# A change to a kernel

A Trainium2 kernel in Tile. Each change is traced through the code before it is run; then its result is given, and at the end why.

## The inputs

From the reference program:

~~~python
D_MODEL = 1024
BATCH = 1
SEQ = 256
DEPTH = 1
GRID_W = 64
N_MEM = 256
EPS = 1e-6
ATT_HEADS = 8
ATT_KV_HEADS = 2
ATT_HEAD_DIM = 64
ATT_WIDTH = ATT_HEADS * ATT_HEAD_DIM
KV_WIDTH = ATT_KV_HEADS * ATT_HEAD_DIM
ROPE_THETA = 10000.0
Q_BLOCK = 128
SGU_GROUPS = 4
SGU_WIDTH = 512
SGU_GROUP_CH = SGU_WIDTH // SGU_GROUPS
SGU_CHUNK = 128
IN_COLS = ATT_WIDTH + 2 * KV_WIDTH + 2 * SGU_WIDTH + 2 * D_MODEL
X_HEADS = 4
X_HEAD_DIM = 128
X_WIDTH = X_HEADS * X_HEAD_DIM
N_GROUPS = 4
EXPERTS_PER_GROUP = 4
N_EXPERTS = N_GROUPS * EXPERTS_PER_GROUP
TOP_K = 2
D_EXPERT = 512
DEPTH_2 = 2
N_MIXERS = 4
HEADS_PER_GROUP = 4
GROUP_WIDTH = D_MODEL // N_MIXERS
HD = GROUP_WIDTH // HEADS_PER_GROUP
MIX_WIDTH = N_MIXERS * GROUP_WIDTH
NSA_HEADS = HEADS_PER_GROUP
NSA_CMP_LEN = 32
NSA_CMP_STRIDE = 16
NSA_CMP_HIDDEN = 4 * HD
NSA_SEL_LEN = 64
NSA_TOPK = 16
NSA_WINDOW = 512
DIFF_HEADS = HEADS_PER_GROUP
DIFF_QK_DIM = HD // 2
DIFF_V_DIM = HD
GLA_HEADS = HEADS_PER_GROUP
HG_DK = HD
def setup_inputs(seed=0):
    out = dict(first_inputs(seed))
    for name, value in second_inputs(seed + 1).items():
        if name != "x":
            out[name + "_2"] = value
    return out
def setup_inputs(seed=0):
    import zlib
    import numpy as np
    out = dict(_drawn_inputs(seed))
    spreads = {}
    factors = {'nsa_qk_gain_2': 3.591,
     'diff_qk_gain_2': 3.562,
     'gla_norm_2': 2.947,
     'hgrn_norm_2': 3.634,
     'ple_norm_2': 19.249,
     'diff_lambda_2': 2.776,
     'diff_norm_2': 4.055}
    for name, (base, spread) in spreads.items():
        noise = np.random.default_rng([zlib.crc32(name.encode()), seed]).standard_normal(out[name].shape)
        drawn = base * np.exp(spread * noise) if base else spread * noise
        out[name] = __import__('jax').numpy.asarray(drawn.astype(out[name].dtype))
    for name, factor in factors.items():
        out[name] = (out[name] * factor).astype(out[name].dtype)
    return out
~~~

## The kernel

This version passes the check below. Parts that the changes do not touch are left out, as marked.

~~~python
# ... lines 1 to 5 stand in the diff
from concourse import mybir
from concourse._compat import with_exitstack
F32 = mybir.dt.float32
F32R = mybir.dt.float32r
I32 = mybir.dt.int32
U32 = mybir.dt.uint32
AF = mybir.ActivationFunctionType
# ... lines 13 to 15 left out
S = 256
# ... lines 17 to 27 left out
def _constants():
# ... lines 29 to 31 left out
    c["ident"] = np.eye(128, dtype=f)
    c["fold"] = np.eye(64, dtype=f)[r % 64]
# ... lines 34 to 51 left out
    sg = np.stack([-ss, ss], -1).reshape(S, 64)
    c["sin"] = sg.reshape(2, 128, 64).transpose(1, 0, 2).reshape(128, 128)
# ... lines 54 to 81 left out
def _layout(i):
# ... lines 83 to 105 left out
    gu = np.stack([i["w_gate"][0], i["w_up"][0]], 1).reshape(16, 2, 2, 4, 128, 512)
    a["w_gu1"] = gu.transpose(0, 1, 2, 4, 3, 5)
    a["w_d1"] = i["w_down"][0].reshape(16, 4, 128, 2, 512).transpose(0, 3, 2, 1, 4)
# ... lines 109 to 134 left out
    gu = np.stack([i["moe_w_gate_2"][0], i["moe_w_up_2"][0]], 1).reshape(8, 2, 2, 4, 128, 7, 512)
    a["w_gu2"] = gu.transpose(0, 5, 1, 2, 4, 3, 6)
    a["w_d2"] = i["moe_w_down_2"][0].reshape(8, 7, 2, 2, 128, D).transpose(0, 1, 2, 4, 3, 5)
    a["lb"] = i["hgrn_lb_logits_2"].reshape(1, 512)
    return {k: np.ascontiguousarray(v) for k, v in a.items()}
class _Prog:
    def __init__(self, ctx, tc, io, dump):
        self.tc, self.nc, self.io, self.dump_to = tc, tc.nc, io, dump
# ... lines 143 to 149 stand in the diff
        self.psC = pool("psC", 2, space=PSUM)
        self.consts = self.cp.tile([128, _CW], F32, name="consts")
        nc.sync.dma_start(self.consts, io["consts"])
# ... lines 153 to 168 stand in the diff
        return self.consts[:, o:o + w]
    def dump(self, name, ap):
        if self.dump_to and name in self.dump_to:
            self.nc.sync.dma_start(self.io["dump_" + name], ap)
    def t8(self, name, dt=F32):
        return self.sp.tile([128, 2048], dt, name=name, tag="t8", bufs=self.counts["t8"])
    def t4(self, name, shape, dt=F32):
        return self.tn("t4", name, shape, dt)
    def tn(self, tag, name, shape, dt=F32):
        return self.sp.tile(shape, dt, name=name, tag=tag, bufs=self.counts[tag])
    def bank(self, pool, name):
# ... lines 180 to 186 stand in the diff
        nc = self.nc
        wh = self.hlp.tile([128, 2048], F32R, name="wh")
        wl = self.hlp.tile([128, 2048], F32R, name="wl")
        nc.scalar.copy(wh[:, :cols], w[:, :cols])
        nc.vector.tensor_tensor(wl[:, :cols], w[:, :cols], wh[:, :cols].bitcast(F32), op=ALU.subtract)
        return wh, wl
    def weights(self, ap, kt):
        w = self.load(ap.rearrange("p k c -> p (k c)"))
        return tuple(t.rearrange("p (k c) -> p k c", k=kt) for t in self.split(w))
    def mm3(self, out, lhs, rhs, first, last):
        nc = self.nc
        nc.tensor.matmul(out, lhs[0], rhs[1], start=first, stop=False)
        nc.tensor.matmul(out, lhs[1], rhs[0], start=False, stop=False)
        nc.tensor.matmul(out, lhs[0], rhs[0], start=False, stop=last)
    def proj_t(self, out, w, m, xt, kt):
        for k in range(kt):
            self.mm3(out, [t[:, k, m * 128:(m + 1) * 128] for t in w], [t[:, k, :] for t in xt], k == 0, k == kt - 1)
    def proj(self, out, w, xt, t, kt):
        for k in range(kt):
            self.mm3(out, [a[:, k, t * 128:(t + 1) * 128] for a in xt], [a[:, k, :] for a in w], k == 0, k == kt - 1)
# ... lines 207 to 221 left out
    def rms_scale(self, x):
# ... lines 223 to 228 left out
        xs = self.t8("xs").rearrange("p (t d) -> p t d", t=2)
# ... lines 230 to 232 left out
    def split_evac(self, hi, lo, src, scale=None):
        nc = self.nc
        if scale is None:
            nc.scalar.copy(hi, src)
            nc.vector.tensor_tensor(lo, src, hi.bitcast(F32), op=ALU.subtract)
        else:
            nc.scalar.activation(hi, src, AF.Identity, scale=scale)
            nc.vector.scalar_tensor_tensor(lo, src, scale, hi.bitcast(F32), op0=ALU.mult, op1=ALU.subtract)
    def transposed(self, xs, gain, pool=None):
        nc = self.nc
        hi = self.t8("xth", F32R).rearrange("p (k t) -> p k t", k=8)
        lo = self.t8("xtl", F32R).rearrange("p (k t) -> p k t", k=8)
        pool = pool or self.psC
        for k2 in range(4):
            ps = self.bank(pool, "ps_tr").rearrange("p (k t) -> p k t", k=2)
            for k in range(2):
                for t in range(2):
                    nc.tensor.transpose(ps[:, k, t * 128:(t + 1) * 128],
                                        xs[:, t, (2 * k2 + k) * 128:(2 * k2 + k + 1) * 128], self.ident)
            for k in range(2):
                kk = 2 * k2 + k
                self.split_evac(hi[:, kk], lo[:, kk], ps[:, k], gain[:, kk:kk + 1])
# ... lines 255 to 257 left out
    def mixer1(self):
        nc, io = self.nc, self.io
        rows = self.t8("rows1")
# ... lines 261 to 268 left out
        for g in range(2):
            w = self.weights(w_in[g], 8)
            ps = self.bank(self.psA, "ps_u").rearrange("p (m t) -> p m t", m=2)
# ... lines 272 to 274 left out
        for g in range(2):
            w = self.weights(w_in[2 + g], 8)
            ps = self.bank(self.psA, "ps_v").rearrange("p (t c) -> p t c", t=2)
# ... lines 278 to 282 left out
        for g in range(3):
            w = self.weights(w_in[4 + g], 8)
            ps = self.bank(self.psA, "ps_q").rearrange("p (t c) -> p t c", t=2)
# ... lines 286 to 295 left out
        for t in range(2):
            st = self.sp.tile([128, 6], F32, name="bnst")
# ... lines 298 to 305 left out
        for n, g in (("q", "g_q"), ("k", "g_k")):
            gr = row(g)
            ct = self.sp.tile([128, 2, 64], F32, name="cos_" + n, bufs=1)
            st = self.sp.tile([128, 2, 64], F32, name="sin_" + n, bufs=1)
# ... lines 310 to 324 left out
        for t in range(2):
            sq = self.sp.tile([128, 10, 64], F32, name="sq")
            for n, h0, h1 in (("q", 0, 8), ("k", 8, 10)):
                ct, st = tab[n]
# ... lines 329 to 339 left out
        ps = self.bank(self.psC, "ps_k").rearrange("p (k t) -> p k t", k=2)
# ... lines 341 to 351 left out
        o_h = self.t4("o_h", [128, 4, 256], F32R)
        o_l = self.t4("o_l", [128, 4, 256], F32R)
# ... lines 354 to 393 left out
        for g in range(2):
            wa = self.weights(io["w_att"][g], 4)
            ws = self.weights(io["w_sgu"][g], 4)
            for m in range(4):
# ... lines 398 to 405 left out
                nc.vector.scalar_tensor_tensor(m_l[:, mm], tmp[:, 0], 0.5, m_h[:, mm].bitcast(F32),
                                               op0=ALU.mult, op1=ALU.subtract)
        for g in range(4):
            w = self.weights(io["w_out"][g], 8)
            ps = self.bank(self.psA, "ps_r").rearrange("p (t c) -> p t c", t=2)
# ... lines 411 to 415 left out
    def attend(self, sc, kts, scale):
# ... lines 417 to 429 left out
        ps = self.bank(self.psB, "ps_p").rearrange("p (k t) -> p k t", k=2)
        for t in range(2):
            for k in range(kts):
                nc.tensor.transpose(ps[:, k, t * 128:(t + 1) * 128], pr[:, t, k * 128:(k + 1) * 128], self.ident)
        p_t = self.sp.tile([128, 2, 256], F32, name="p_t", bufs=3)
        nc.scalar.copy(p_t, ps)
        return p_t
    def cross_kv(self):
        nc, io = self.nc, self.io
        mem = self.t8("mem").rearrange("p (t d) -> p t d", t=2)
# ... lines 440 to 443 left out
        for g in range(2):
            w = self.weights(io["w_ckv"][g], 8)
            ps = self.bank(self.psA, "ps_ck").rearrange("p (m t) -> p m t", m=2)
            for m in range(2):
                self.proj_t(ps[:, m], w, m, mt, 8)
            nc.scalar.copy(self.ck_t[:, 2 * g:2 * g + 2], ps)
        for g in range(2):
            w = self.weights(io["w_ckv"][2 + g], 8)
            ps = self.bank(self.psA, "ps_cv").rearrange("p (t c) -> p t c", t=2)
            for t in range(2):
                self.proj(ps[:, t], w, mt, t, 8)
            nc.scalar.copy(self.cv[:, :, g * 256:(g + 1) * 256], ps)
    def cross(self):
        nc, io = self.nc, self.io
        xt = self.transposed(self.rms_scale(self.x), self.gcols[:, 1])
        q_t = self.t4("q_t", [128, 4, 256])
        for g in range(2):
            w = self.weights(io["w_cq"][g], 8)
            ps = self.bank(self.psA, "ps_cq").rearrange("p (m t) -> p m t", m=2)
            for m in range(2):
                self.proj_t(ps[:, m], w, m, xt, 8)
            nc.scalar.copy(q_t[:, 2 * g:2 * g + 2], ps)
        o_h = self.t4("o_h", [128, 4, 256], F32R)
        o_l = self.t4("o_l", [128, 4, 256], F32R)
        for h in range(4):
            sc = self.bank(self.psB, "ps_s").rearrange("p (t k) -> p t k", t=2)
# ... lines 470 to 472 left out
            ps_o = self.bank(self.psC, "ps_o")
            for kt in range(2):
                nc.tensor.matmul(ps_o[:, :256], self.cv[:, kt, h * 128:(h + 1) * 128], p_t[:, kt], start=kt == 0, stop=kt == 1)
            self.split_evac(o_h[:, h], o_l[:, h], ps_o[:, :256])
        for g in range(2):
            w = self.weights(io["w_co"][g], 4)
            for t in range(2):
                ps = self.bank(self.psA, "ps_co")
                self.proj(ps, w, (o_h, o_l), t, 4)
# ... lines 482 to 484 left out
    def logits(self, xs, gain, w_r, n):
# ... lines 486 to 488 left out
        xt = self.sp.tile([128, 8, 256], F32, name="x_t", tag="t8", bufs=self.counts["t8"])
        for k2 in range(4):
            ps = self.bank(self.psC, "ps_tr").rearrange("p (k t) -> p k t", k=2)
            for k in range(2):
                for t in range(2):
                    nc.tensor.transpose(ps[:, k, t * 128:(t + 1) * 128],
                                        xs[:, t, (2 * k2 + k) * 128:(2 * k2 + k + 1) * 128], self.ident)
            nc.scalar.activation(xt[:, 2 * k2], ps[:, 0], AF.Identity, scale=gain[:, 2 * k2:2 * k2 + 1])
            nc.vector.tensor_scalar(xt[:, 2 * k2 + 1], ps[:, 1], gain[:, 2 * k2 + 1:2 * k2 + 2], None, op0=ALU.mult)
        ps = self.bank(self.psC, "ps_lg")[:, :2 * n].rearrange("p (t n) -> p t n", t=2)
        for t in range(2):
            for k in range(8):
                nc.tensor.matmul(ps[:, t], xt[:, k, t * 128:(t + 1) * 128], wr[:, k], start=k == 0, stop=k == 7)
# ... lines 502 to 507 stand in the diff
        oh = self.small(name + "_oh", 2, n)
        nc.vector.tensor_reduce(m, v, axis=AX.X, op=ALU.max)
        nc.vector.tensor_tensor(oh, v, m[:, :, None].to_broadcast([128, 2, n]), op=ALU.is_equal)
        nc.vector.tensor_tensor(oh, oh, tie[:, None, :].to_broadcast([128, 2, n]), op=ALU.mult)
        nc.vector.tensor_reduce(km, oh, axis=AX.X, op=ALU.max)
        nc.vector.tensor_tensor(oh, oh, km[:, :, None].to_broadcast([128, 2, n]), op=ALU.is_equal)
        return m, oh
    def top2(self, v, n, tie):
# ... lines 516 to 521 left out
        nc.vector.tensor_tensor(ex, m2, m1, op=ALU.subtract)
# ... lines 523 to 532 left out
    def ranks(self, mask, n):
        nc = self.nc
        ps = self.bank(self.psC, "ps_rk")[:, :2 * n].rearrange("p (t n) -> p t n", t=2)
# ... lines 536 to 541 left out
    def split_rows(self, xs):
# ... lines 543 to 545 left out
        for t in range(2):
            nc.scalar.copy(h[:, t], xs[:, t])
            nc.vector.tensor_tensor(l[:, t], xs[:, t], h[:, t].bitcast(F32), op=ALU.subtract)
        return h, l
    def overflow_flag(self, mask, n, rows):
        nc = self.nc
        ps = self.bank(self.psC, "ps_ct")[:, :n]
# ... lines 553 to 555 left out
        nc.vector.tensor_reduce(m, ps, axis=AX.X, op=ALU.max)
# ... lines 557 to 559 left out
    def overflow(self, flag, parts, gain, comb, rk, n, rows, nf, gu, down):
        nc, tc = self.nc, self.tc
        over = self.small("over", 2, n)
        nc.vector.scalar_tensor_tensor(over, rk, rows - 1000.5, comb, op0=ALU.is_gt, op1=ALU.mult)
        some = nc.values_load(flag[0:1, 0:1])
        with tc.If(some > 0):
            idr = self.sp.tile([128, 128], F32R, name="idr", bufs=1)
            nc.vector.tensor_copy(idr, self.ident)
            xt = self.sp.tile([128, 8, 256], F32, name="xo", tag="t8", bufs=self.counts["t8"])
            for k in range(8):
                ps = self.bank(self.psC, "ps_xo")[:, :256]
                for t in range(2):
                    for h in range(2):
                        nc.tensor.matmul(ps[:, t * 128:(t + 1) * 128], parts[h][:, t, k * 128:(k + 1) * 128], idr,
                                         start=h == 0, stop=h == 1)
                nc.scalar.activation(xt[:, k], ps, AF.Identity, scale=gain[:, k:k + 1])
            ov = nc.dram_tensor(f"over{n}", (n, 128, 2), F32, kind="Internal").ap()
            for t in range(2):
                nc.sync.dma_start(ov[:, :, t].rearrange("n p -> p n"), over[:, t])
            with tc.For_i(0, n, 1) as e:
                oc = self.sp.tile([128, 2], F32, name="oc")
                nc.sync.dma_start(oc, ov[bass.ds(e, 1)].rearrange("o p t -> (o p) t"))
                y = [self.bank(self.psA, "ps_oy") for _ in range(4)]
# ... lines 583 to 588 stand in the diff
                            for k in range(8):
# ... lines 590 to 596 stand in the diff
                        nc.vector.tensor_tensor(ht[:, sl], ht[:, sl], acc[1][m], op=ALU.mult)
                    for c in range(2):
                        w = self.load(down(e, f, c))
                        for q, k, h, r in self.down_parts(w, nf, c):
                            for t in range(2):
                                nc.tensor.matmul(y[2 * t + h], ht[:, k, t * 128:(t + 1) * 128], r,
                                                 start=f == 0 and k == 0, stop=f == nf - 1 and k == 3)
                for t in range(2):
                    for c in range(2):
                        xo = self.x[:, t, c * 512:(c + 1) * 512]
                        nc.vector.scalar_tensor_tensor(xo, y[2 * t + c], oc[:, t:t + 1], xo, op0=ALU.mult, op1=ALU.add)
# ... lines 608 to 611 left out
    def moe1(self):
        nc, io = self.nc, self.io
        gain = self.gcols[:, 3]
# ... lines 615 to 617 left out
        ps = self.logits(xs, gain, io["w_r1"], 20)
        lg = self.small("lg", 2, 20)
        nc.vector.tensor_tensor(lg, ps, br[:, None, :].to_broadcast([128, 2, 20]), op=ALU.add)
        parts = self.split_rows(xs)
        gm, sel = self.first_max("grp", lg[:, :, :4], 4, self.c("tie4"))
        ge, gv = self.small("ge", 2, 4), self.small("gv", 2)
        nc.vector.tensor_tensor(ge, lg[:, :, :4], gm[:, :, None].to_broadcast([128, 2, 4]), op=ALU.subtract)
# ... lines 625 to 631 left out
        es = self.small("es", 2, 4)
        nc.vector.tensor_reduce(es, full.rearrange("p t g e -> p t e g"), axis=AX.X, op=ALU.add)
        w4, m4 = self.top2(es, 4, self.c("tie4"))
        nc.vector.tensor_tensor(w4, w4, gv[:, :, None].to_broadcast([128, 2, 4]), op=ALU.mult)
        comb, mask = self.small("comb", 2, 16), self.small("mask", 2, 16)
        for o, a in ((comb, w4), (mask, m4)):
            nc.vector.tensor_tensor(o.rearrange("p t (g e) -> p t g e", g=4), a[:, :, None, :].to_broadcast(sh), selb,
                                    op=ALU.mult)
        rk = self.ranks(mask, 16)
        flag = self.overflow_flag(mask, 16, 64)
# ... lines 642 to 704 stand in the diff
                nc.vector.tensor_tensor(xs, xs, y[2 * t + c], op=ALU.add)
        self.overflow(flag, parts, gain, comb, rk, 16, 64, 1,
                      lambda e, f, a, c: io["w_gu1"][bass.ds(e, 1), a, c].rearrange("o p k c -> (o p) (k c)"),
                      lambda e, f, c: io["w_d1"][bass.ds(e, 1), c].rearrange("o p k c -> (o p) (k c)"))
        self.dump("x3", self.x)
    def final_norm1(self):
        nc = self.nc
        g = self.t8("g_final")
# ... lines 713 to 726 left out
    def mixer2(self, l):
        nc, io = self.nc, self.io
# ... lines 729 to 741 left out
        def rows_of(g, name):
            w = self.weights(w_in[g], 8)
            ps = self.bank(self.psA, name).rearrange("p (t c) -> p t c", t=2)
# ... lines 745 to 747 left out
        def cols_of(g, name):
            w = self.weights(w_in[g], 8)
            ps = self.bank(self.psA, name).rearrange("p (m t) -> p m t", m=2)
# ... lines 751 to 754 left out
        ps = rows_of(0, "ps_rf")
        nc.scalar.copy(zz[:, :, :256], ps)
        w = tuple(a[:, :1248].rearrange("p (k c) -> p k c", k=8)
                  for a in self.split(self.load(io[f"w_sm_{l}"].rearrange("p k c -> p (k c)"), 1248), 1248))
        ps = self.bank(self.psA, "ps_sm").rearrange("p (m t) -> p m t", m=2)
        self.proj_t(ps[:, 0], w, 0, xt, 8)
        for k in range(8):
            self.mm3(ps[:28, 1], [a[:, k, 128:156] for a in w], [a[:, k, :] for a in xt], k == 0, k == 7)
        k2 = self.tn("t2", "k2", [128, 2, 256])
        for j in range(2):
            nc.vector.tensor_copy(k2[:64, j], ps[64 * j:64 * j + 64, 0])
            nc.scalar.copy(k2[64:, j, :255], ps[64 * j:64 * j + 64, 0, 1:])
        sm = self.sp.tile([28, 256], F32, name="sm", bufs=1)
        nc.vector.tensor_copy(sm, ps[:28, 1])
        ps = self.bank(self.psC, "ps_y")
# ... lines 770 to 772 left out
        ps2 = self.bank(self.psC, "ps_ng")
        for t in range(2):
            nc.tensor.transpose(ps2[:, t * 32:t * 32 + 28], sm[:, t * 128:(t + 1) * 128], self.ident[:28, :28])
# ... lines 776 to 786 left out
        if l == 1:
# ... lines 788 to 791 left out
            nc.vector.tensor_tensor(lbt, lbt, lbm[:, 0, None, :].to_broadcast([128, 2, 256]), op=ALU.subtract)
# ... lines 793 to 797 left out
            nc.vector.tensor_tensor(lbm[:, 0], lbm[:, 0], lbt[:, 0], op=ALU.subtract)
# ... lines 799 to 816 left out
        ps = cols_of(1, "ps_gqk")
        nc.scalar.mul(qt[:, 2], ps[:, 0], 32 ** -0.5)
        nc.scalar.copy(kt[:, 2], ps[:, 1])
        ps = cols_of(2, "ps_rq")
        nc.scalar.copy(qt[:, :2], ps)
        ps = self.bank(self.psC, "ps_kh").rearrange("p (c t) -> p c t", c=2)
# ... lines 823 to 835 left out
        ps = rows_of(3, "ps_nq")
        nc.scalar.copy(qn[:, :, :256], ps)
        ps = rows_of(4, "ps_nk")
# ... lines 839 to 865 left out
        ps = turned(lambda c, t: qn[:, t, c * 128:(c + 1) * 128], "ps_nqt")
        nc.scalar.activation(q_t, ps, AF.Identity, scale=gc[:, 0:1])
        ps = turned(lambda c, t: kk[:, t, c].rearrange("p a d -> p (a d)"), "ps_nkt")
# ... lines 869 to 989 left out
        nc, io = self.nc, self.io
        ps = self.bank(self.psC, "ps_ch")[:15].rearrange("p (j c) -> p j c", j=2)
# ... lines 992 to 1007 left out
        nc.scalar.activation(hid, ps, AF.Tanh, scale=0.5)
        nc.vector.scalar_tensor_tensor(hid, hid, 1.0, ps, op0=ALU.add, op1=ALU.mult)
        ps = self.bank(self.psC, "ps_cht")[:, :64].rearrange("p (j c n) -> p j c n", j=2, c=2)
# ... lines 1011 to 1019 left out
        ps = self.bank(self.psC, "ps_cc")
# ... lines 1021 to 1032 left out
        ps = self.bank(self.psC, "ps_kct")
# ... lines 1034 to 1066 left out
        ps = self.bank(self.psC, "ps_pc")
# ... lines 1068 to 1113 left out
    def diff(self, l, q_t, k_t, dv, lam, oall):
# ... lines 1115 to 1127 left out
        for h in range(4):
# ... lines 1129 to 1131 left out
            for c in range(2):
                g = 2 * h + c
                u, r = g // 4, slice(32 * (g % 4), 32 * (g % 4) + 32)
                sc = self.bank(self.psB, "ps_ds")
# ... lines 1136 to 1141 left out
                for t in range(2):
                    sl = slice(t * 128, t * 128 + 128 * (t + 1))
# ... lines 1144 to 1147 left out
                prs.append(pr)
            nc.vector.reciprocal(sm, sm)
            nc.vector.tensor_scalar(sm[:, 2:], sm[:, 2:], nlam, None, op0=ALU.mult)
            for t in range(2):
                sl = slice(t * 128, t * 128 + 128 * (t + 1))
# ... lines 1153 to 1155 left out
            ps = self.bank(self.psB, "ps_dp").rearrange("p (n t) -> p n t", n=4)
            for n in range(3):
                nc.tensor.transpose(ps[:, n], prs[0][:, n * 128:(n + 1) * 128], self.ident)
            pt = self.sp.tile([128, 3, 128], F32, name="dpt", tag="pt")
            nc.any.tensor_copy(pt, ps[:, :3])
            vs = slice(h * 64, h * 64 + 64)
            nc.tensor.matmul(ps_o[:, 0, h], pt[:, 0], dv[:, 0, vs], start=True, stop=True)
            nc.tensor.matmul(ps_o[:, 1, h], pt[:, 1], dv[:, 0, vs], start=True, stop=False)
            nc.tensor.matmul(ps_o[:, 1, h], pt[:, 2], dv[:, 1, vs], start=False, stop=True)
        nc.scalar.copy(oall[:, :, :256], ps_o.rearrange("p t h d -> p t (h d)"))
    def ple_rows(self, l):
        nc, io = self.nc, self.io
# ... lines 1168 to 1171 left out
        nc.scalar.copy(ph, p)
        nc.vector.tensor_tensor(pl, p, ph.bitcast(F32), op=ALU.subtract)
        pp = self.sp.tile([128, 2, D], F32, name="pp", bufs=1)
        w = self.weights(io[f"w_pp_{l}"], 2)
        for t in range(2):
            for c in range(2):
                ps = self.bank(self.psB, "ps_pp")
                for k in range(2):
                    self.mm3(ps, [a[:, k, t * 128:(t + 1) * 128] for a in (ph, pl)],
                             [a[:, k, c * 512:(c + 1) * 512] for a in w], k == 0, k == 1)
                nc.scalar.copy(pp[:, t, c * 512:(c + 1) * 512], ps)
        return pp
    def ple(self, l, pp):
        nc, io = self.nc, self.io
        xt = self.transposed(self.rms_scale(self.x), self.gcols[:, 6 + 3 * l])
        for g in range(4):
            w = self.weights(io[f"w_ple_{l}"][g], 8)
            ps = self.bank(self.psA, "ps_pl").rearrange("p (t c) -> p t c", t=2)
            for t in range(2):
                self.proj(ps[:, t], w, xt, t, 8)
            sl = slice(g * 256, (g + 1) * 256)
# ... lines 1193 to 1197 left out
    def ffn(self):
        nc, io = self.nc, self.io
        xt = self.transposed(self.rms_scale(self.x), self.gcols[:, 5])
        y = [self.bank(self.psA, "ps_fy") for _ in range(4)]
        for j in range(14):
            wg = self.weights(io["w_fg"][j], 8)
            wu = self.weights(io["w_fu"][j], 8)
            hh = self.sp.tile([128, 2, 256], F32R, name="ffh")
            hl = self.sp.tile([128, 2, 256], F32R, name="ffl")
            for m in range(2):
                ps = self.bank(self.psB, "ps_fg").rearrange("p (a t) -> p a t", a=2)
                self.proj_t(ps[:, 0], wg, m, xt, 8)
                self.proj_t(ps[:, 1], wu, m, xt, 8)
                sg = self.sp.tile([128, 256], F32, name="ffs")
                nc.scalar.activation(sg, ps[:, 0], AF.Silu)
                nc.vector.tensor_tensor(sg, sg, ps[:, 1], op=ALU.mult)
                nc.scalar.copy(hh[:, m], sg)
                nc.vector.tensor_tensor(hl[:, m], sg, hh[:, m].bitcast(F32), op=ALU.subtract)
            wd = self.weights(io["w_fd"][j], 2)
            for k in range(2):
                for t in range(2):
                    for c in range(2):
                        self.mm3(y[2 * t + c], [a[:, k, t * 128:(t + 1) * 128] for a in (hh, hl)],
# ... lines 1221 to 1226 left out
    def moe2(self):
        nc, io = self.nc, self.io
        gain = self.gcols[:, 8]
        xs = self.rms_scale(self.x)
        ps = self.logits(xs, gain, io["w_r2"], 8)
        lg = self.small("lg", 2, 8)
        nc.vector.tensor_copy(lg, ps)
        parts = self.split_rows(xs)
# ... lines 1235 to 1293 stand in the diff
        self.dump("h1b", self.x)
@with_exitstack
def tile_two_blocks(ctx, tc, io, out, dump=None, start=None):
    p = _Prog(ctx, tc, io, dump)
    mix2 = dict(t8=5, t4=3, t3=7, t2=6)
    def block1():
        with p.phase("mix1", 3, t8=5, t4=8):
# ... lines 1301 to 1303 left out
        with p.phase("moe1", 3, t8=2):
            p.moe1()
    def layer0():
        with p.phase("mix2_0", 2, **mix2):
            if not start:
                p.final_norm1()
            p.mixer2(0)
        with p.phase("ffn", 4, t8=3):
            p.ffn()
            p.ple(0, p.ple_rows(0))
# ... lines 1314 to 1320 stand in the diff
    for f in (block1, layer0, layer1):
        if not start or f.__name__ == start:
            f()
    p.nc.sync.dma_start(out, p.x)
def kernel(**inputs):
    import concourse.bacc as _bacc
    import concourse.tile as _tile
    from concourse.bass_utils import run_bass_kernel_spmd as _run
    nc = _bacc.Bacc("TRN2", target_bir_lowering=False, num_devices=1)
    arrays, io = {}, {}
    for name, a in _layout({k: np.asarray(v) for k, v in inputs.items()}).items():
# ... lines 1332 to 1338 stand in the diff
~~~

## The check

Each version is built for the chip and then run in the instruction-level simulator with its race detector on. The run must end, and the outputs must be finite and agree with the reference within bounds. A version can fail by a data race, a semaphore race, a deadlock, NaN or inf, wrong values, a read of memory that it has not written, or a refusal by the build. The simulator fills memory that was never written with NaN and refuses most reads of bytes that still belong to an earlier tile. Tile gives a tile its slot at its first write; tiles of one tag take their slots in the order in which the code first writes them, while other ready work may be reordered; a deadlock over slots is found when the kernel is built. The race detector takes semaphore waits and drains, with what follows from them, as order. Queue order serves between TensorE's matmuls and transposes, except in the row-tile case below; on another engine it does not order a compute instruction's write after an earlier compute instruction's read, whatever the distance. It also counts as data races, when nothing orders them, two engines on one PSUM bank and 32-partition quadrant, reads included; two matmuls from different row tiles of one tiling mode into one bank and quadrant; and two Pool instructions in which different Q7 cores both read or both write the same 16 partitions, the cores being counted from each operand's start partition. A wait on an engine's compute instruction covers its earlier compute instructions. Most reads of SBUF or PSUM bytes last written under another tensor's name are refused, padding included.

## Change 1, to the kernel above

~~~diff
--- before.py
+++ after.py
@@ -1,5 +1,6 @@
 import math
 from contextlib import ExitStack, contextmanager
+from functools import partial
 import numpy as np
 import concourse.bass as bass
 import concourse.tile as tile
@@ -143,7 +144,8 @@
         nc = tc.nc
         pool = lambda name, bufs, **k: ctx.enter_context(tc.tile_pool(name=name, bufs=bufs, **k))
         self.cp = pool("cp", 1)
-        self.rawp = pool("raw", 4)
+        self.raws = [pool("raw", 4)] * 4
+        self.turn_of = 0
         self.sp = None
         self.psA = pool("psA", 4, space=PSUM)
         self.psB = pool("psB", 2, space=PSUM)
@@ -153,16 +155,24 @@
         self.ident = self.c("ident")
         self.x = self.cp.tile([128, 2, D], F32, name="xres")
         nc.sync.dma_start(self.x, io["x"])
+        self.side = []
         self.gcols = self.cp.tile([128, 10, 8], F32, name="gcols")
         nc.sync.dma_start(self.gcols, io["gcols"].rearrange("p (n k) -> p n k", k=8))
         self.neghalf = self.cp.tile([128, 8], F32, name="neghalf")
         nc.vector.memset(self.neghalf, -0.5)
         self.junk = self.cp.tile([128, D], mybir.dt.bfloat16, name="junk")
     @contextmanager
-    def phase(self, name, hl, **counts):
+    def phase(self, name, hl, raw=0, **counts):
         self.counts = counts
-        with self.tc.tile_pool(name=name + "_w", bufs=hl) as self.hlp, self.tc.tile_pool(name=name, bufs=2) as self.sp:
+        with ExitStack() as ctx:
+            pool = lambda n, bufs: ctx.enter_context(self.tc.tile_pool(name=name + n, bufs=bufs))
+            self.hlp, self.sp = pool("_w", hl), pool("", 2)
+            first = self.raws
+            if raw:
+                self.raws = first + [pool("_r", raw)] * raw
+            self.turn_of = 0
             yield
+            self.raws = first
         self.sp = None
     def c(self, name):
         o, w = _COFF[name]
@@ -180,7 +190,8 @@
         return pool.tile([128, 512], F32, name=name, tag=pool.name)
     def load(self, ap, cols=2048):
         nc = self.nc
-        w = self.rawp.tile([128, 2048], F32, name="raw")
+        w = self.raws[self.turn_of % len(self.raws)].tile([128, 2048], F32, name="raw")
+        self.turn_of += 1
         nc.sync.dma_start(w[:, :cols], ap)
         return w
     def split(self, w, cols=2048):
@@ -502,6 +513,10 @@
         return ps
     def small(self, name, *shape):
         return self.sp.tile([128, *shape], F32, name=name, bufs=1)
+    def fill(self, n=1):
+        for _ in range(n):
+            if self.side:
+                self.side.pop(0)()
     def first_max(self, name, v, n, tie):
         nc = self.nc
         m, km = self.small(name + "_m", 2), self.small(name + "_k", 2)
@@ -583,6 +598,7 @@
                 for f in range(nf):
                     acc = []
                     for a, pool in ((0, self.psB), (1, self.psC)):
+                        self.turn_of = 0
                         w = [self.load(gu(e, f, a, c)).rearrange("p (k c) -> p k c", k=4) for c in range(2)]
                         pss = [self.bank(pool, "ps_og").rearrange("p (m t) -> p m t", m=2) for _ in range(2)]
                         for m in range(4):
@@ -590,7 +606,7 @@
                                 nc.tensor.matmul(pss[m // 2][:, m % 2], w[k // 4][:, k % 4, m * 128:(m + 1) * 128], xt[:, k],
                                                  start=k == 0, stop=k == 7)
                         acc.append(pss)
-                    ht = self.sp.tile([128, 4, 256], F32, name="hto", bufs=1)
+                    ht = self.t8("hto")[:, :1024].rearrange("p (k t) -> p k t", k=4)
                     for m in range(2):
                         sl = slice(2 * m, 2 * m + 2)
                         nc.scalar.activation(ht[:, sl], acc[0][m], AF.Silu)
@@ -642,63 +658,98 @@
         self.dump("comb", comb)
         y = [self.bank(self.psA, "ps_y") for _ in range(4)]
         fold = self.c("fold")
-        for g in range(4):
+        st = {}
+        def places(g):
             oh = self.sp.tile([128, 2, 4, 2, 64], F32R, name="oh")
             for t in range(2):
                 nc.vector.tensor_tensor(oh[:, t], self.c("slots")[:, None, None, :64].to_broadcast([128, 4, 2, 64]),
                                         rk[:, t, 4 * g:4 * g + 4, None, None].to_broadcast([128, 4, 2, 64]), op=ALU.is_equal)
-            xe = self.sp.tile([128, 8, 4, 2, 64], F32R, name="xe")
-            for k in range(8):
-                ps = self.bank(self.psC, "ps_ga")[:, :256].rearrange("p (e s) -> p e s", e=4)
-                for n, (t, h) in enumerate((t, h) for t in range(2) for h in range(2)):
-                    nc.tensor.matmul(ps, parts[h][:, t, k * 128:(k + 1) * 128], oh[:, t, :, 0], start=n == 0, stop=n == 3)
-                self.split_evac(xe[:, k, :, 0], xe[:, k, :, 1], ps, gain[:, k:k + 1])
-            for e4 in range(4):
-                e = 4 * g + e4
-                ps = self.bank(self.psC, "ps_oh")
-                for t in range(2):
-                    nc.tensor.transpose(ps[:, t * 128:(t + 1) * 128], oh[:, t, e4].bitcast(F32), self.ident)
-                for t in range(2):
-                    nc.tensor.matmul(ps[:, 256:257], oh[:, t, e4].bitcast(F32), comb[:, t, e:e + 1], start=t == 0, stop=t == 1)
-                oht = self.sp.tile([128, 256], F32R, name="oht")
-                cw = self.sp.tile([128, 1], F32, name="cw")
-                nc.scalar.copy(oht, ps[:, :256])
-                nc.scalar.copy(cw, ps[:, 256:257])
-                gu_t = []
-                for a in range(2):
-                    ps = self.bank(self.psB, "ps_gu")
-                    for c in range(2):
-                        wh, wl = self.weights(io["w_gu1"][e, a, c], 4)
-                        for k in range(4):
-                            for n, w in enumerate((wh, wl)):
-                                nc.tensor.matmul(ps, xe[:, 4 * c + k, e4], w[:, k], start=c + k + n == 0,
-                                                 stop=c == 1 and k == 3 and n == 1)
-                    sb = self.sp.tile([128, 512], F32, name="gu_sb")
-                    nc.any.tensor_copy(sb, ps)
-                    pt = self.bank(self.psC, "ps_gt")[:, :256].rearrange("p (f s) -> p f s", f=4)
-                    for f in range(4):
-                        nc.tensor.matmul(pt[:, f], sb[:, f * 128:(f + 1) * 128], fold, start=True, stop=True)
-                    gu_t.append(pt)
-                    if a == 0:
-                        sg = self.sp.tile([128, 4, 64], F32, name="sg")
-                        nc.scalar.activation(sg, pt, AF.Silu)
-                nc.vector.tensor_tensor(sg, sg, gu_t[1], op=ALU.mult)
-                ht = self.sp.tile([128, 4, 2, 64], F32R, name="ht")
-                nc.scalar.copy(ht[:, :, 0], sg)
-                nc.vector.tensor_tensor(ht[:, :, 1], sg, ht[:, :, 0].bitcast(F32), op=ALU.subtract)
-                for c in range(2):
-                    wh, wl = self.weights(io["w_d1"][e, c], 4)
-                    ps = self.bank(self.psC, "ps_d")
-                    for k in range(4):
-                        for n, w in enumerate((wh, wl)):
-                            nc.tensor.matmul(ps, ht[:, k], w[:, k], start=k + n == 0, stop=k == 3 and n == 1)
-                    o_h = self.sp.tile([128, 512], F32R, name="oe_h")
-                    o_l = self.sp.tile([128, 512], F32R, name="oe_l")
-                    self.split_evac(o_h, o_l, ps, cw)
-                    for t in range(2):
-                        for n, o in enumerate((o_h, o_l)):
-                            nc.tensor.matmul(y[2 * t + c], oht[:, t * 128:(t + 1) * 128], o, start=e + n == 0,
-                                             stop=e == 15 and n == 1)
+            st["oh", g] = oh
+            st["xe", g] = self.sp.tile([128, 8, 4, 2, 64], F32R, name="xe")
+        def gather(g, k):
+            oh, xe = st["oh", g], st["xe", g]
+            ps = self.bank(self.psC, "ps_ga")[:, :256].rearrange("p (e s) -> p e s", e=4)
+            for n, (t, h) in enumerate((t, h) for t in range(2) for h in range(2)):
+                nc.tensor.matmul(ps, parts[h][:, t, k * 128:(k + 1) * 128], oh[:, t, :, 0], start=n == 0, stop=n == 3)
+            self.split_evac(xe[:, k, :, 0], xe[:, k, :, 1], ps, gain[:, k:k + 1])
+        def turn(e):
+            oh = st["oh", e // 4]
+            ps = self.bank(self.psC, "ps_oh")
+            for t in range(2):
+                nc.tensor.transpose(ps[:, t * 128:(t + 1) * 128], oh[:, t, e % 4].bitcast(F32), self.ident)
+            for t in range(2):
+                nc.tensor.matmul(ps[:, 256:257], oh[:, t, e % 4].bitcast(F32), comb[:, t, e:e + 1], start=t == 0, stop=t == 1)
+            oht = self.sp.tile([128, 256], F32R, name="oht", bufs=4)
+            cw = self.sp.tile([128, 1], F32, name="cw", bufs=4)
+            nc.scalar.copy(oht, ps[:, :256])
+            nc.scalar.copy(cw, ps[:, 256:257])
+            st["oht", e] = oht, cw
+        def up(e, a):
+            xe = st["xe", e // 4]
+            ps = self.bank(self.psB, "ps_gu")
+            for c in range(2):
+                w = self.weights(io["w_gu1"][e, a, c], 4)
+                for k in range(4):
+                    for n in range(2):
+                        nc.tensor.matmul(ps, xe[:, 4 * c + k, e % 4], w[n][:, k], start=c + k + n == 0,
+                                         stop=c == 1 and k == 3 and n == 1)
+                self.fill()
+            sb = self.sp.tile([128, 512], F32, name="gu_sb", bufs=3)
+            if a:
+                nc.vector.tensor_copy(sb, ps)
+            else:
+                nc.scalar.copy(sb, ps)
+            st["gu", e, a] = sb
+        def hidden(e):
+            pt = self.bank(self.psC, "ps_gt").rearrange("p (a f s) -> p a f s", a=2, f=4)
+            for a in range(2):
+                for f in range(4):
+                    nc.tensor.matmul(pt[:, a, f], st["gu", e, a][:, f * 128:(f + 1) * 128], fold, start=True, stop=True)
+            sg = self.sp.tile([128, 4, 64], F32, name="sg")
+            nc.scalar.activation(sg, pt[:, 0], AF.Silu)
+            nc.vector.tensor_tensor(sg, sg, pt[:, 1], op=ALU.mult)
+            ht = self.sp.tile([128, 4, 2, 64], F32R, name="ht")
+            nc.scalar.copy(ht[:, :, 0], sg)
+            nc.vector.tensor_tensor(ht[:, :, 1], sg, ht[:, :, 0].bitcast(F32), op=ALU.subtract)
+            st["ht", e] = ht
+        def down(e):
+            ht = st["ht", e]
+            for c in range(2):
+                w = self.weights(io["w_d1"][e, c], 4)
+                ps = self.bank(self.psC, "ps_d")
+                for k in range(4):
+                    for n in range(2):
+                        nc.tensor.matmul(ps, ht[:, k], w[n][:, k], start=k + n == 0, stop=k == 3 and n == 1)
+                o = [self.sp.tile([128, 512], F32R, name="oe" + n, bufs=3) for n in "hl"]
+                self.split_evac(o[0], o[1], ps, st["oht", e][1])
+                st["o", e, c] = o
+        def scatter(e):
+            for c in range(2):
+                for t in range(2):
+                    for n in range(2):
+                        nc.tensor.matmul(y[2 * t + c], st["oht", e][0][:, t * 128:(t + 1) * 128], st["o", e, c][n],
+                                         start=e + n == 0, stop=e == 15 and n == 1)
+        places(0)
+        for k in range(8):
+            gather(0, k)
+        for e in range(18):
+            if e < 16:
+                up(e, 0)
+            if 0 < e < 17:
+                hidden(e - 1)
+            if e < 16:
+                up(e, 1)
+                self.side.append(partial(turn, e))
+                if e == 15:
+                    self.fill(99)
+                if e < 12:
+                    if e % 4 == 0:
+                        places(e // 4 + 1)
+                    self.side += [partial(gather, e // 4 + 1, 2 * (e % 4) + k) for k in range(2)]
+            if e > 1:
+                scatter(e - 2)
+            if 0 < e < 17:
+                down(e - 1)
         for t in range(2):
             for c in range(2):
                 xs = self.x[:, t, c * 512:(c + 1) * 512]
@@ -1235,59 +1286,89 @@
         comb, mask = self.top2(lg, 8, self.c("tie8"))
         rk = self.ranks(mask, 8)
         flag = self.overflow_flag(mask, 8, 128)
-        for g in range(4):
+        st = {}
+        def places(g):
             oh = self.sp.tile([128, 2, 2, 128], F32R, name="oh")
             nc.vector.tensor_tensor(oh, self.c("slots")[:, None, None, :].to_broadcast([128, 2, 2, 128]),
                                     rk[:, :, 2 * g:2 * g + 2, None].to_broadcast([128, 2, 2, 128]), op=ALU.is_equal)
-            xe = [self.sp.tile([128, 8, 256], F32R, name="xe" + n) for n in "hl"]
-            for k in range(8):
-                ps = self.bank(self.psC, "ps_ga")[:, :256]
-                for n, (t, h) in enumerate((t, h) for t in range(2) for h in range(2)):
-                    nc.tensor.matmul(ps, parts[h][:, t, k * 128:(k + 1) * 128], oh[:, t].rearrange("p e s -> p (e s)"),
-                                     start=n == 0, stop=n == 3)
-                self.split_evac(xe[0][:, k], xe[1][:, k], ps, gain[:, k:k + 1])
-            for e2 in range(2):
-                e = 2 * g + e2
-                es = slice(e2 * 128, e2 * 128 + 128)
-                ps = self.bank(self.psC, "ps_oh")
-                for t in range(2):
-                    nc.tensor.transpose(ps[:, t * 128:(t + 1) * 128], oh[:, t, e2].bitcast(F32), self.ident)
-                oht = self.sp.tile([128, 256], F32R, name="oht")
-                nc.scalar.copy(oht, ps[:, :256])
-                yd = [self.bank(self.psB, "ps_yd") for _ in range(2)]
-                for f in range(7):
-                    gu = []
-                    for a in range(2):
-                        ps = self.bank(self.psA, "ps_gu")
-                        for c in range(2):
-                            w = self.weights(io["w_gu2"][e, f, a, c], 4)
-                            for k in range(4):
-                                self.mm3(ps, [p[:, 4 * c + k, es] for p in xe], [p[:, k] for p in w], c + k == 0,
-                                         c == 1 and k == 3)
-                        gu.append(ps)
-                    h = self.sp.tile([128, 512], F32, name="he")
-                    nc.scalar.activation(h, gu[0], AF.Silu)
-                    nc.vector.tensor_tensor(h, h, gu[1], op=ALU.mult)
-                    ps = self.bank(self.psC, "ps_ht")
+            st["oh", g] = oh
+            st["xe", g] = [self.t8("xe" + n, F32R).rearrange("p (k s) -> p k s", k=8) for n in "hl"]
+        def gather(g, k):
+            oh, xe = st["oh", g], st["xe", g]
+            ps = self.bank(self.psC, "ps_ga")[:, :256]
+            for n, (t, h) in enumerate((t, h) for t in range(2) for h in range(2)):
+                nc.tensor.matmul(ps, parts[h][:, t, k * 128:(k + 1) * 128], oh[:, t].rearrange("p e s -> p (e s)"),
+                                 start=n == 0, stop=n == 3)
+            self.split_evac(xe[0][:, k], xe[1][:, k], ps, gain[:, k:k + 1])
+        def turn(e):
+            ps = self.bank(self.psC, "ps_oh")
+            for t in range(2):
+                nc.tensor.transpose(ps[:, t * 128:(t + 1) * 128], st["oh", e // 2][:, t, e % 2].bitcast(F32), self.ident)
+            oht = self.sp.tile([128, 256], F32R, name="oht")
+            nc.scalar.copy(oht, ps[:, :256])
+            st["oht", e] = oht
+        def up(e, f):
+            xe = st["xe", e // 2]
+            es = slice(e % 2 * 128, e % 2 * 128 + 128)
+            gu = []
+            for a in range(2):
+                ps = self.bank(self.psA, "ps_gu")
+                for c in range(2):
+                    w = self.weights(io["w_gu2"][e, f, a, c], 4)
                     for k in range(4):
-                        nc.tensor.transpose(ps[:, k * 128:(k + 1) * 128], h[:, k * 128:(k + 1) * 128], self.ident)
-                    ht = [self.sp.tile([128, 4, 128], F32R, name="ht" + n) for n in "hl"]
-                    self.split_evac(ht[0].rearrange("p k s -> p (k s)"), ht[1].rearrange("p k s -> p (k s)"), ps)
-                    for c in range(2):
-                        w = self.weights(io["w_d2"][e, f, c], 2)
-                        for k in range(2):
-                            for n in range(2):
-                                self.mm3(yd[n], [p[:, 2 * c + k] for p in ht], [p[:, k, n * 512:(n + 1) * 512] for p in w],
-                                         f + c + k == 0, f == 6 and c + k == 2)
+                        self.mm3(ps, [p[:, 4 * c + k, es] for p in xe], [p[:, k] for p in w], c + k == 0,
+                                 c == 1 and k == 3)
+                    self.fill()
+                gu.append(ps)
+            h = self.sp.tile([128, 512], F32, name="he")
+            nc.scalar.activation(h, gu[0], AF.Silu)
+            nc.vector.tensor_tensor(h, h, gu[1], op=ALU.mult)
+            st["h", e, f] = h
+        def down(e, f):
+            h = st["h", e, f]
+            if f == 0:
+                st["yd", e] = [self.bank(self.psB, "ps_yd") for _ in range(2)]
+            yd = st["yd", e]
+            ps = self.bank(self.psC, "ps_ht")
+            for k in range(4):
+                nc.tensor.transpose(ps[:, k * 128:(k + 1) * 128], h[:, k * 128:(k + 1) * 128], self.ident)
+            ht = [self.sp.tile([128, 4, 128], F32R, name="ht" + n) for n in "hl"]
+            self.split_evac(ht[0].rearrange("p k s -> p (k s)"), ht[1].rearrange("p k s -> p (k s)"), ps)
+            for c in range(2):
+                w = self.weights(io["w_d2"][e, f, c], 2)
+                for k in range(2):
+                    for n in range(2):
+                        self.mm3(yd[n], [p[:, 2 * c + k] for p in ht], [p[:, k, n * 512:(n + 1) * 512] for p in w],
+                                 f + c + k == 0, f == 6 and c + k == 2)
+            if f == 6:
+                st["o", e] = []
                 for c in range(2):
                     o = [self.sp.tile([128, 512], F32R, name="oe" + n) for n in "hl"]
                     self.split_evac(o[0], o[1], yd[c])
-                    for t in range(2):
-                        ps = self.bank(self.psC, "ps_sc")
-                        for n in range(2):
-                            nc.tensor.matmul(ps, oht[:, t * 128:(t + 1) * 128], o[n], start=n == 0, stop=n == 1)
-                        xo = self.x[:, t, c * 512:(c + 1) * 512]
-                        nc.vector.scalar_tensor_tensor(xo, ps, comb[:, t, e:e + 1], xo, op0=ALU.mult, op1=ALU.add)
+                    st["o", e].append(o)
+        def scatter(e, c, t):
+            ps = self.bank(self.psC, "ps_sc")
+            for n in range(2):
+                nc.tensor.matmul(ps, st["oht", e][:, t * 128:(t + 1) * 128], st["o", e][c][n], start=n == 0, stop=n == 1)
+            xo = self.x[:, t, c * 512:(c + 1) * 512]
+            nc.vector.scalar_tensor_tensor(xo, ps, comb[:, t, e:e + 1], xo, op0=ALU.mult, op1=ALU.add)
+        places(0)
+        for k in range(8):
+            gather(0, k)
+        for n in range(57):
+            e, f = divmod(n, 7)
+            if n < 56:
+                if f == 2:
+                    self.side.append(partial(turn, e))
+                if e % 2 == 1 and e < 7 and f == 3:
+                    places(e // 2 + 1)
+                    self.side += [partial(gather, e // 2 + 1, k) for k in range(8)]
+                up(e, f)
+            if n > 0:
+                down(*divmod(n - 1, 7))
+                if f == 0:
+                    self.side += [partial(scatter, e - 1, c, t) for c in range(2) for t in range(2)]
+        self.fill(99)
         self.overflow(flag, parts, gain, comb, rk, 8, 128, 7,
                       lambda e, f, a, c: io["w_gu2"][bass.ds(e, 1), f, a, c].rearrange("o p k c -> (o p) (k c)"),
                       lambda e, f, c: io["w_d2"][bass.ds(e, 1), f, c].rearrange("o p k c -> (o p) (k c)"))
@@ -1314,7 +1395,7 @@
     def layer1():
         with p.phase("mix2_1", 2, **mix2):
             p.mixer2(1)
-        with p.phase("moe2", 3, t8=2):
+        with p.phase("moe2", 3, raw=3, t8=4):
             p.moe2()
         with p.phase("ple1", 3, t8=3):
             p.ple(1, p.ple_rows(1))
@@ -1332,7 +1413,7 @@
         arrays[f"in_{name}"] = a
         io[name] = nc.dram_tensor(f"in_{name}", a.shape, mybir.dt.from_np(a.dtype), kind="ExternalInput").ap()
     out = nc.dram_tensor("out_0", (128, 2, D), F32, kind="ExternalOutput").ap()
-    with _tile.TileContext(nc) as tc:
+    with _tile.TileContext(nc, schedule_with_timeline_sim=True) as tc:
         tile_two_blocks(tc, io, out)
     r = _run(nc, [arrays], core_ids=[0])
     return r.results[0]["out_0"].transpose(1, 0, 2).reshape(1, S, D)
~~~

### Trace

1. Hunks in order.
- Import of `partial`.
- `rawp` becomes `raws`, four references to one 4-slot pool, with a counter `turn_of`.
- `self.side` queue; `phase` may add a pool `_r` of `raw` slots.
- `load` picks the pool by `turn_of % len(self.raws)`.
- `fill` pops queued closures.
- `overflow`: `turn_of = 0` per half; `hto` moves to tag `t8`.
- `moe1` is pipelined: `oht`, `cw` bufs 4; `gu_sb`, `oeh`, `oel` bufs 3; `oh`, `xe`, `sg`, `ht` bufs 2; `ps_gt` now a whole psC bank.
- `moe2` is pipelined: `xeh`, `xel` move to `t8`; psA, psB, psC as before.
- Phase `moe2`: `raw=3, t8=4`. `schedule_with_timeline_sim=True`.

2. `load`. Outside `moe2` the list holds one pool, so behaviour is unchanged. In `moe2` seven entries: turns 0-3 use `raw`, 4-6 use `moe2_r`. Each raw tile is released after `split` reads it. In `overflow`, the reset gives gate and up turns 0, 1 and the down loads turns 2, 3, all in the 4-slot pool; two are live at once per half.

3. `t8` in `moe1`, 2 slots. Tiles: `xs`, `x_t`, `xo`, now `hto`. `xs` is last read by `split_rows`, `x_t` by the logits matmuls. Inside the `If`, `xo` and `hto` are live together: 2 of 2. With `nf` = 1 there is one `hto` per trip. `ht[:, sl]` writes columns 0-1023, and `ht[:, k, ...]` reads only those. The allocations inside `split_rows` (lines 543-545) are left out.

4. `moe1` queue by hand. Each `up` pops two entries, one per `c`.
- e=0: both `up` find the queue empty. Then queued: turn 0, gather(1,0), gather(1,1).
- e=1: `up(1,0)` pops turn 0 and gather(1,0); `up(1,1)` pops gather(1,1). `down(0)` finds `st["oht", 0]`.
- e=3: queued at the end: turn 3, gather(1,6), gather(1,7).
- e=4: `up(4,0)` has `xe = st["xe", 1]`.

5. Is `xe` of group 1 complete when expert 4 reads it? The read is `nc.tensor.matmul(ps, xe[:, 4 * c + k, e % 4], w[n][:, k], ...)`, with `self.fill()` after the k loop. At c=0 it reads k 0-3, written during trips 1 and 2; `fill` then pops turn 3. At c=1 it reads k 4, 5, 6, 7. Gathers (1,4) and (1,5) were queued at e=2 and traced during e=3. Gather(1,6) is popped only by the `fill` after the c=1 matmuls, and gather(1,7) only at c=0 of `up(4,1)`. So the matmuls on `xe[:, 6, 0]` and `xe[:, 7, 0]` are traced before any writer of those bytes.

6. What do those bytes hold? The writer is `self.split_evac(xe[:, k, :, 0], xe[:, k, :, 1], ps, ...)` in `gather` alone; `places` only names the tile. Per partition `xe` is 8 × 4 × 2 × 64 × 4 = 16384 bytes, 2048 per k, so k=6 and k=7 are bytes 12288-16383. Dependencies follow the traced order, so the two reads come first and the gathers wait behind them as write-after-read. The tile got its slot at gather(1,0), the second of two slots, while group 0 holds the first. Under the name of this tile nothing has written those bytes; they lie in space the earlier phases' pools may have used, or were never written. The read happens on every schedule. It repeats at e=8, where the slot's tail still belongs to group 0's `xe`, and at e=12.

7. Could a slot deadlock stop the build before that? Tags in `moe1`:
- `oh`, 2 slots: `places(2)` at e=4 needs the slot of group 0, last read by turn 3, traced inside `up(4,0)`, earlier. Closed.
- `xe`: gather(2,0) at e=5 needs group 0's slot, last read in `up(3,1)`.
- `gu_sb`, 3 slots: order (0,0), (0,1), (1,0), then `hidden(0)` frees two before (1,1).
- `oht`, 4 slots: turn e runs in trip e+1, `scatter(e)` in trip e+2; at most two or three live.
- `oeh`, 3 slots: `scatter(e - 2)` precedes `down(e - 1)`, so at most two are live at each write.
- `ht`: `hidden(e-1)` and `down(e-1)` share a trip.
- psA: four `y` banks of four, first written at `scatter(0)`. psB: one `ps_gu` open while fills use psC only. The psC tiles of `gather`, `turn`, `hidden` and `down` are each evacuated inside their own function.
No cycle forms from these lines.

8. Tail of `moe1`. At e=12 to 14 only turns are queued; `self.fill(99)` at e=15 traces turn 15 before `down(15)` at e=16. `scatter(0)` sets `start` at e+n=0 for each of the four banks, and `scatter(15)` at e=17 stops them.

9. `hidden`. `pt` is 2 × 4 × 64 = 512 fp32, one bank. All eight matmuls have `start=True, stop=True`; the Trainium skill, "PSUM — Partial Sum Buffer", states that a first matmul clears bits and not data, so the earlier columns survive. The Silu read and the VectorE read of the same bank are chained through `sg`. `nc.vector.tensor_copy(sb, ps)` and `nc.scalar.copy(sb, ps)` are single readers of their bank. In `turn`, the accumulation into column 256 follows the transposes, so its bits stay set between t=0 and t=1.

10. `moe2` queue. Each `up` pops four. At e=1, f=3 eight gathers are queued before `up`, traced during f=3 and f=4, well before `up(2,0)`. Scatters of e-1 are queued after `down(e-1, 6)` at f=0 and traced in `up(e,1)`. `oeh` has 2 slots for the two `c`, freed six trips before the next use. `yd` of expert e is first written at `down(e,0)`, after the evacuation in `down(e-1,6)`. At n=56 the last scatters drain through `fill(99)`. `t8` with 4 slots holds two groups of `xeh`, `xel` once `xs` and `x_t` are released; group 2's first write at e=3 follows the last read of group 0 at e=1. `he` has two live tiles in 2 slots.

11. Space. `moe1` grows by 2 KiB (`oht`), 2 KiB (`gu_sb`) and 4 KiB (`oe`), less 4 KiB (`hto`). In `moe2`, `xe` gives up 32 KiB, `t8` gains 16 KiB by two... corrected in the next step.

12. Correction: `t8` tiles are 8 KiB, and the old `xeh`, `xel` were 2 tags × 2 slots × 8 KiB = 32 KiB. `t8` gains 16 KiB, `moe2_r` adds 24 KiB, `hto` frees 4 KiB: net 4 KiB more. The totals depend on left-out allocations and cannot be formed.

13. Weighing. The read of step 5 and 6 is certain on every schedule and is met at expert 4 of `moe1`, before anything in `moe2`. A refusal for space is possible but unsupported, the growth being 4 KiB per phase. The bytes are unwritten under the tile's name, so the forecast is a refused read of unwritten or foreign memory.

Verdict before the run: it reads memory that it has not written, or goes out of bounds (chance of passing: 3 in 100).

### Result

The version read memory that it had not written, or went out of bounds.

~~~text
RuntimeError: Attempt to read data for sbuf tensor xe_2655 (id: 270) accessed memory that's potentially conflicting with
  - cv_136 (line 188, id: 19)
~~~

## Trying a fix

Step 5 found this fault: `xe_2655` is likely group 1's tile, its tail still holding `cv_136`, a tile likely left by the cross phase. A repair must trace both outstanding gathers before `up(e, 0)` opens a group. Draining there also cures e=8 and e=12.

~~~diff
--- before.py
+++ after.py
@@ -734,4 +734,6 @@
             gather(0, k)
         for e in range(18):
+            if e % 4 == 0:
+                self.fill(99)
             if e < 16:
                 up(e, 0)
~~~

At e=4, 8 and 12 the drain traces one turn and the last two gathers, so all eight k slices precede the group's first expert. At e=0 and 16 the queue is empty. No tile is added, and `oht` has four slots for at most three live tiles. The drained psC banks are evacuated one by one. In `moe2` the eight gathers finish at f=4. What remains is a fault in `moe2` or `overflow` that the early stop hid. Chance of passing: 86 in 100.

The patched version passed the check.

By the printed code, with the drain all eight gathers of a group precede its first expert; the run passed, and no fault hidden in `moe2` or `overflow` showed. The patch cures the fault. The two gathers need not come before the whole of `up(e, 0)`, as the try put it: it is enough that each is traced before the c=1 matmul that reads its slice. The patch gives up placing one turn and two gathers among the matmuls of a group's first expert: the turn after c=0 of `up(e, 0)`, one gather after its c=1, and the other after c=0 of `up(e, 1)`. By a count of the queue, spreading the eight gathers over the first three trips of the group before would also serve. That `cv_136` came from the cross phase was a guess at left-out lines; the patched version was not run on a chip.

## Why change 1 failed

The rule comes from the check: most reads of bytes last written under another tensor's name are refused, and this matmul's was. Dependencies follow the traced order, so a writer traced after its reader cannot supply it. Before the change, the eight gathers of a group stood ahead of its expert loop.

The code settles the chip: expert 4's gate product would use stale bytes (not run).

The trace in hindsight. The forecast was right, and steps 5 and 6 decided it. Step 11 breaks off at "`t8` gains 16 KiB by two"; step 12 restates it, and 16 + 24 − 32 − 4 = 4 KiB holds. Step 11 also leaves out the two added slots of `cw`, which are small. Step 2 says that each raw tile is released after `split` reads it; in `overflow` no `split` is called, and the matmuls read the raw tiles themselves. Step 3 left the allocations of `split_rows` open, and step 12 the space totals. The build succeeded, which settles the doubts on space and slot deadlock. The repeats at e=8 and e=12 were not reached in the failing run, and the patched version removes them with the same drain.

To carry over. When a change defers the writers of a tile into a queue that is drained at fixed points, run the queue by hand at a group boundary and check that each slice's writer is popped before the first instruction that reads that slice.
